# A change to a kernel

A Trainium2 kernel in raw Bass. Each change is traced through the code before it is run; then its result is given, and at the end why.

## The inputs

From the reference program:

~~~python
D_MODEL = 2048
BATCH = 1
SEQ = 256
DEPTH = 2
N_MIXERS = 2
N_HEADS = 16
HEAD_DIM = D_MODEL // N_HEADS
D_FF = 4 * D_MODEL
CONV_WIDTH = 3
Q_BLOCK = 128
N_ATTN_LAYERS = (DEPTH + 1) // 2
N_CONV_LAYERS = DEPTH // 2
N_MOD = 6
DEEPNORM_ALPHA = (2.0 * DEPTH) ** 0.25
DEEPNORM_BETA = (8.0 * DEPTH) ** -0.25
LN_EPS = 1e-5
MOD_INIT_SCALE = 0.1
kernel_name = "hybrid_stickbreak_shortconv_deepnorm_adaln"
_drawn_inputs = setup_inputs
def setup_inputs(seed: int = 0) -> dict:
    key = jax.random.key(seed)
    ks = jax.random.split(key, 20)
    d, f = D_MODEL, D_FF
    nrm = jax.random.normal
    x = nrm(ks[0], (BATCH, SEQ, d), jnp.float32)
    c = nrm(ks[1], (BATCH, d), jnp.float32)
    mod_w = nrm(ks[2], (DEPTH, d, N_MOD * d), jnp.float32) * (d ** -0.5) * MOD_INIT_SCALE
    mod_b = nrm(ks[3], (DEPTH, N_MOD * d), jnp.float32) * 0.01
    ln_g = 1.0 + 0.02 * nrm(ks[4], (DEPTH, 2, d), jnp.float32)
    ln_b = 0.02 * nrm(ks[5], (DEPTH, 2, d), jnp.float32)
    v_col_scale = jnp.concatenate([jnp.ones((2 * d,), jnp.float32),
                                   jnp.full((d,), DEEPNORM_BETA, jnp.float32)])
    attn_w_qkv = nrm(ks[6], (N_ATTN_LAYERS, d, 3 * d), jnp.float32) * (d ** -0.5) * v_col_scale
    attn_w_o = nrm(ks[7], (N_ATTN_LAYERS, d, d), jnp.float32) * (d ** -0.5) * DEEPNORM_BETA
    conv_w_in = nrm(ks[8], (N_CONV_LAYERS, d, 3 * d), jnp.float32) * (d ** -0.5)
    conv_w = nrm(ks[9], (N_CONV_LAYERS, CONV_WIDTH, d), jnp.float32) * (CONV_WIDTH ** -0.5)
    conv_b = nrm(ks[10], (N_CONV_LAYERS, d), jnp.float32) * 0.01
    conv_w_out = nrm(ks[11], (N_CONV_LAYERS, d, d), jnp.float32) * (d ** -0.5) * DEEPNORM_BETA
    mlp_w1 = nrm(ks[12], (DEPTH, d, f), jnp.float32) * (d ** -0.5) * DEEPNORM_BETA
    mlp_b1 = nrm(ks[13], (DEPTH, f), jnp.float32) * 0.01
    mlp_w2 = nrm(ks[14], (DEPTH, f, d), jnp.float32) * (f ** -0.5) * DEEPNORM_BETA
    mlp_b2 = nrm(ks[15], (DEPTH, d), jnp.float32) * 0.01
    return {"x": x, "c": c, "mod_w": mod_w, "mod_b": mod_b, "ln_g": ln_g, "ln_b": ln_b,
            "attn_w_qkv": attn_w_qkv, "attn_w_o": attn_w_o,
            "conv_w_in": conv_w_in, "conv_w": conv_w, "conv_b": conv_b, "conv_w_out": conv_w_out,
            "mlp_w1": mlp_w1, "mlp_b1": mlp_b1, "mlp_w2": mlp_w2, "mlp_b2": mlp_b2}
def setup_inputs(seed=0):
    import zlib
    import numpy as np
    out = dict(_drawn_inputs(seed))
    spreads = {}
    factors = {'mod_b': 5.646, 'conv_b': 8.0, 'mlp_b1': 8.0, 'mlp_b2': 5.372}
    for name, (base, spread) in spreads.items():
        noise = np.random.default_rng([zlib.crc32(name.encode()), seed]).standard_normal(out[name].shape)
        drawn = base * np.exp(spread * noise) if base else spread * noise
        out[name] = __import__('jax').numpy.asarray(drawn.astype(out[name].dtype))
    for name, factor in factors.items():
        out[name] = (out[name] * factor).astype(out[name].dtype)
    return out
~~~

## The kernel

This version passes the check below. Parts that the changes do not touch are left out, as marked.

~~~python
from contextlib import ExitStack
import numpy as np
import concourse.bass as bass
from concourse import mybir
F32 = mybir.dt.float32
F32R = mybir.dt.float32r
ALU = mybir.AluOpType
ACT = mybir.ActivationFunctionType
P = 128
CREDIT_RAW = 8
CREDIT_SPLIT = 4
CREDIT_BANKS = 2
# ... lines 13 to 15 left out
def build_trunk(nc, x, c, mod_w, mod_b, ln_g, ln_b, attn_w_qkv, attn_w_o,
                conv_w_in, conv_w, conv_b, conv_w_out, mlp_w1, mlp_b1, mlp_w2, mlp_b2, out):
    _, T, D = x.shape
    DEPTH = mod_w.shape[0]
    FF = mlp_w1.shape[2]
    KT = D // P
    TT = T // P
    HEADS = KT
    GC = 512
    GT = GC // P
    NCH = 8
    CK = KT // NCH
    NG = D // GC
    FC = FF // D
    SLOTS = 4
    ALPHA = (2.0 * DEPTH) ** 0.25
    EPS = 1e-5
# ... lines 33 to 41 stand in the diff
    W_MLP[1] = W_COUT + NG
    W_END = W_MLP[1] + 2 * NG * FC
    W_TAIL = [W_O, W_CIN - NG, W_COUT, W_END - NG]
    N_CHUNKS = W_END * NCH
    S_CONV = NG * FC
    S_MLP = [0, S_CONV + 2 * NG]
    U_MLP = [0, NG * FC + 3 * NG]
# ... lines 49 to 58 stand in the diff
    WT = WIDE // P
    HALVES = D // WIDE
    UNIT_ORDER = [GATE_M, SHIFT_F, SCALE_F, GATE_F, UNITS + SHIFT_M, UNITS + SCALE_M, UNITS + SHIFT_F,
                  UNITS + GATE_M, UNITS + SCALE_F, UNITS + GATE_F]
    GATES = [GATE_M, GATE_F, UNITS + GATE_M, UNITS + GATE_F]
    STARTS = QUARTERS + 1
    N_BLOCKS = STARTS + HALVES * len(UNIT_ORDER)
    PAIRS = KT // 2
    START_TILES = 2 * PAIRS
    PART_OPS = 2 * PAIRS + 1
    def start_tiles(b):
        return slice(b * GT // 2, (b + 1) * GT // 2) if b < 2 else slice((b - 1) * GT, b * GT)
# ... lines 71 to 77 left out
        return sum(not is_gate(i) for i in range(2, b + 1))
    def mods_written(b):
        return 2 * STARTS + sum(not is_gate(i) for i in range(STARTS, b + 1))
    def chained(i):
        if i < START_TILES:
            return i // PAIRS * PART_OPS + 2 * (i % PAIRS + 1)
        return 2 * PART_OPS + i - START_TILES + 1
    def tile_loaded(i):
        return 16 * sum(2 if s < START_TILES else 1 for s in range(i % RING, i + 1, RING))
# ... lines 87 to 108 stand in the diff
    def h_highs(n, t, q):
        return n * TT * NG + H_HIGH_ORDER.index((t, q)) + 1
    def h_lows(n, t, q):
# ... lines 112 to 114 left out
    for n0, n1, unit in ((N_MLP0 + 8, W_TAIL[1] * NCH + 20, UNITS + SHIFT_F),
                         (W_CIN * NCH + 8, W_COUT * NCH + 20, UNITS + SCALE_F),
                         (W_MLP[1] * NCH + 12, W_MLP[1] * NCH + 160, UNITS + GATE_F)):
        first, last, free = done, block_of(unit) * KT, 0
# ... lines 119 to 140 left out
    with ctx:
        def sb(name, shape, dt=F32):
            return ctx.enter_context(nc.sbuf_tensor(name, shape, dt))
        def sem(name):
            return ctx.enter_context(nc.semaphore(name))
        with ExitStack() as early:
            q_t = early.enter_context(nc.sbuf_tensor("q_t", [P, KT, T], F32))
            k_t = early.enter_context(nc.sbuf_tensor("k_t", [P, KT, T], F32))
            v_tok = early.enter_context(nc.sbuf_tensor("v_tok", [P, TT, D], F32))
            early.enter_context(nc.sbuf_tensor("under_res", [P, TT, D], F32))
        hid_high = sb("hid_high", [P, KT, T], F32R)
        hid_low = sb("hid_low", [P, KT, T], F32R)
        y = sb("y", [P, KT, T])
        x_t = v_tok[:, :, :].rearrange("p t d -> p (t d)").rearrange("p (k t) -> p k t", t=T)
        res = sb("res", [P, TT, D])
        h_high = sb("h_high", [P, KT, T], F32R)
        h_low = sb("h_low", [P, KT, T], F32R)
        raw = sb("raw", [P, NCH, CK, GC])
        w_high = sb("w_high", [P, SLOTS, CK, GC], F32R)
        w_low = sb("w_low", [P, SLOTS, CK, GC], F32R)
# ... lines 161 to 163 left out
        stage = sb("stage", [P, 2, GT, T])
        gated = sb("gated", [P, GT, T + 2])
        ZC = T + P
        sig_rows = stage[:, :, :, :].rearrange("p a g t -> p (a g t)")
        soft = [sig_rows[:, i * ZC:(i + 1) * ZC] for i in range(2)]
# ... lines 169 to 172 left out
        mod = sb("mod", [P, DEPTH * MODT])
        cond = sb("cond", [P, 2, KT])
        coef = sb("coef", [P, LNS - 1, 3, KT])
        coef0 = sb("coef0", [P, KT])
        ident = sb("ident", [P, P])
# ... lines 178 to 185 left out
        bank = [ctx.enter_context(nc.psum_tensor(f"bank{i}", [P, 512], F32)) for i in range(8)]
        mod_ps = bank[4]
        z_ps = [bank[0], bank[5], bank[6], bank[7]]
        o_ps = [bank[2][:, 0:T], bank[3][:, 0:T]]
        x_ps = [bank[5], bank[6], bank[7], bank[4]]
        gate_ps = [bank[6], bank[7]]
# ... lines 192 to 203 stand in the diff
        c_turned = sem("c_turned")
        small_in = sem("small_in")
        x_in = sem("x_in")
# ... lines 207 to 211 left out
        mod_in = [sem(f"mod_in{r}") for r in range(RING)]
        raw_used = sem("raw_used")
        high_done = sem("high_done")
        chunk_mult = sem("chunk_mult")
        banks_free = sem("banks_free")
        parts_out = sem("parts_out")
# ... lines 218 to 229 left out
        turned = sem("turned")
        turned_out = sem("turned_out")
        cond_act = sem("cond_act")
        cond_dve = sem("cond_dve")
        coefs = sem("coefs")
        h_act = sem("h_act")
        h0_high = sem("h0_high")
        h0_done = sem("h0_done")
        att_z, att_act, att_l = sem("att_z"), sem("att_act"), sem("att_l")
        att_sp, att_spm, att_cum = sem("att_sp"), sem("att_spm"), sem("att_cum")
        att_a, att_am, att_o = sem("att_a"), sem("att_am"), sem("att_o")
# ... lines 241 to 258 left out
        qkv_rows = attn_w_qkv[0].rearrange("(k p) n -> p k n", p=P)
# ... lines 260 to 277 left out
        y_tok = flat(y[:, :, :]).rearrange("p (t d) -> p t d", t=TT)
# ... lines 279 to 283 left out
        def cols(g):
            return slice(g * GC, (g + 1) * GC)
        def toks(t):
            return slice(t * P, (t + 1) * P)
        block = ctx.enter_context(nc.Block())
        @block.sync
# ... lines 290 to 297 stand in the diff
                    n, g = divmod(w - W_CIN, NG)
                    return cin_rows, 0, (1, 2, 0)[n] * D + g * GC
                if W_COUT <= w < W_MLP[1]:
                    return cout_rows, 0, (w - W_COUT) * GC
                layer = int(w >= W_MLP[1])
                f, g = divmod(w - W_MLP[layer], 2 * NG)
                if g < NG:
# ... lines 305 to 313 stand in the diff
                    k = k0 + CK * (n % NCH)
                    src = rows[:, k:k + CK, col:col + GC]
                sp_.wait_ge(raw_used, n + 1)
                sp_.dma_start(raw[:, n % NCH, :, :], src).then_inc(raw_in[n % NCH], 16)
            def load_tiles(i0, i1):
                for i in range(i0, i1):
                    b, k = divmod(i, KT)
                    if i >= RING:
                        sp_.wait_ge(mod_chain, chained(i - RING))
                    if b == 0:
                        part, pair = divmod(i, PAIRS)
                        part_cols = slice(part * GC // 2, (part + 1) * GC // 2)
                        for a in range(2):
                            sp_.dma_start(mod_raw[:, i % RING, a * GC:(a + 1) * GC].rearrange("p (u n) -> p u n", u=2),
                                          mod_units[:, 2 * pair + a, 0:2, part_cols]).then_inc(mod_in[i % RING], 16)
                    elif b < QUARTERS:
                        sp_.dma_start(mod_raw[:, i % RING, :].rearrange("p (a n) -> p a n", a=2),
                                      mod_units[:, k, 0:2, b * GC:(b + 1) * GC]).then_inc(mod_in[i % RING], 16)
                    else:
                        unit, half = unit_of(b + 1)
                        col = unit % UNITS * D + half * WIDE
# ... lines 335 to 352 stand in the diff
            heads0 = TILE_AT[N_HEADS] - N_HEAD_TILES
            for i in range(AHEAD):
                load_chunk(N_HEADS + AHEAD + i)
# ... lines 356 to 367 left out
        def _(pool):
# ... lines 369 to 389 left out
            def step(ins):
                n_coef[0] += 1
                ins.then_inc(coefs, 1)
                pool.wait_ge(coefs, n_coef[0])
# ... lines 394 to 414 left out
        def _(act):
# ... lines 416 to 424 left out
            for b, parts in enumerate(batches):
                row = 0 if b else KT
                for part in parts:
                    n = part.shape[0]
                    act.dma_start(vrow[row:row + n, b, :], part).then_inc(small_in, 16)
                    row += n
            act.nop().then_inc(banks_free, CREDIT_BANKS)
            act.wait_ge(c_turned, 1)
            act.activation(cond[:, 0, :], c_ps, ACT.Exp, scale=-1.0).then_inc(cond_act, 1)
            act.wait_ge(turned, 5)
            act.activation(vec[:, 0:V_CW], bank[7][:, 0:V_CW], ACT.Copy).then_inc(turned_out, 1)
            act.activation(vec[:, V_CW:V_ALL], bank[6][:, 0:V_ALL - V_CW], ACT.Copy).then_inc(turned_out, 1)
            def empty_x(b):
                g, t = divmod(b, TT)
                act.wait_ge(turned, 5 + b + 1)
                act.activation(x_t[:, GT * g:GT * (g + 1), toks(t)],
                               x_in_ps(b)[:, :].rearrange("p (k t) -> p k t", k=GT), ACT.Copy
                               ).then_inc(turned_out, 1)
            for b in range(TT):
                empty_x(b)
            def load_gate(n):
                unit = GATES[n]
                col = unit % UNITS * D
                act.dma_start(gate_row[:, :], mod_b[unit // UNITS, col:col + D].partition_broadcast(P)
                              ).then_inc(gate_in, 16)
# ... lines 450 to 452 left out
            def load_y(layer, t):
                act.dma_start(y_tok[:, t, :], mlp_b2[layer].partition_broadcast(P)).then_inc(y_in, 16)
# ... lines 455 to 459 left out
            def high(n):
                act.wait_ge(raw_in[n % NCH], n // NCH * 16 + 16)
                act.wait_ge(chunk_mult, n + 1 if n // NCH < END else n - SLOTS + 1)
                act.activation(chunk_slots(n)[0], raw[:, n % NCH], ACT.Copy).then_inc(high_done, 1)
            def highs(w, late=None, first=SLOTS):
                for j in range(first, NCH):
                    high(w * NCH + j)
                    if late and j == SLOTS:
                        late()
# ... lines 469 to 508 stand in the diff
                if n == QC:
                    load_gate(0)
            def empty(par, dst):
                act.activation(dst(0), bank[2 * par][:, :], ACT.Copy)
                act.activation(dst(1), bank[2 * par + 1][:, :], ACT.Copy).then_inc(banks_free, 1)
# ... lines 514 to 541 stand in the diff
            for s in range(2, HEADS + 2):
                if LEAD <= s < HEADS:
                    soft_log(s)
# ... lines 545 to 548 left out
                act.activation(probs[:, a % 3, :], z_ps[a % 4][:, 0:ZC], ACT.Exp).then_inc(att_a, 1)
# ... lines 550 to 553 left out
            def make_h(n, t, q):
# ... lines 555 to 560 left out
                for m in range(GT):
                    k = q * GT + m
                    ins = act.activation(turned_h(q)[:, m, :], x_ps[i % NG][:, m * P:(m + 1) * P], ACT.Identity,
                                         scale=coef[:, n, A_, k:k + 1], bias=coef[:, n, B_, k:k + 1])
# ... lines 565 to 661 left out
        def _(dve):
# ... lines 663 to 671 left out
            def add_tiles(i0, i1):
                for i in range(i0, i1):
                    b, k = divmod(i, KT)
                    rows = mod_raw[:, i % RING, :]
                    dve.wait_ge(mod_in[i % RING], tile_loaded(i))
                    if b == 0:
                        part, pair = divmod(i, PAIRS)
                        sums = [mod_acc[:, part, 0:GC], mod_acc[:, part, GC:WIDE]]
                        for a in range(2):
                            k = 2 * pair + a
                            if pair == 0:
                                dve.tensor_scalar(sums[a], rows[:, a * GC:(a + 1) * GC], cond[:, 1, k:k + 1], None,
                                                  ALU.mult).then_inc(mod_chain, 1)
                            else:
                                dve.wait_ge(mod_chain, chained(i - 1) - 1 + a)
                                dve.scalar_tensor_tensor(out=sums[a], in0=rows[:, a * GC:(a + 1) * GC],
                                                         scalar=cond[:, 1, k:k + 1], in1=sums[a],
                                                         op0=ALU.mult, op1=ALU.add).then_inc(mod_chain, 1)
                        if pair == PAIRS - 1:
                            dve.wait_ge(mod_chain, chained(i))
                            dve.tensor_tensor(sums[0], sums[0], sums[1], ALU.add).then_inc(mod_chain, 1)
                        continue
                    acc = mod_acc[:, (b + 1) % 2, :]
                    if k == 0:
                        dve.tensor_scalar(acc, rows, cond[:, 1, k:k + 1], None, ALU.mult).then_inc(mod_chain, 1)
                    else:
                        dve.wait_ge(mod_chain, chained(i - 1))
                        dve.scalar_tensor_tensor(out=acc, in0=rows, scalar=cond[:, 1, k:k + 1], in1=acc,
                                                 op0=ALU.mult, op1=ALU.add).then_inc(mod_chain, 1)
            def write_block(b):
# ... lines 702 to 707 left out
                if b < STARTS:
                    ks = start_tiles(b)
# ... lines 710 to 720 left out
                if is_gate(b):
                    dve.wait_ge(gate_in, 16 * (GATES.index(unit) + 1))
                    for i in range(2):
                        row = gate_row[:, half * WIDE + i * GC:half * WIDE + (i + 1) * GC]
                        dve.tensor_tensor(row, row, gate_ps[i][:, :], ALU.add).then_inc(gate_done, 1)
                    return
                t = unit * KT + half * WT
# ... lines 728 to 737 stand in the diff
                dve.tensor_tensor(low_, raw[:, n % NCH], high.bitcast(F32), ALU.subtract).then_inc(raw_used, 1)
            def step(n):
                low(n)
                if n in WRITE_AFTER:
                    write_block(WRITE_AFTER[n])
                add_tiles(TILE_AT[n], TILE_AT[n] + TILES_OF[n])
                if n % QC == QC - 1 and n // QC + 1 < QUARTERS:
                    low_h0(n // QC + 2)
            def steps(w, between=None, late=None, late_at=SLOTS, each=None, first=SLOTS):
                for j in range(first, SLOTS + NCH):
                    if between and j == NCH:
                        between()
                    step(w * NCH + j)
                    if late and j == late_at:
# ... lines 752 to 780 stand in the diff
                    softplus(s)
                if s == HEADS_WRITE:
# ... lines 783 to 791 left out
            def take(n, g, t):
# ... lines 793 to 798 left out
                ins = dve.scalar_tensor_tensor(out=scaled[:, t, :], in0=gate_row[:, cols(g)], scalar=1.0,
# ... lines 800 to 806 left out
                rows = res[:, t, cols(g)]
                if n % 2 == 0:
                    ins = dve.scalar_tensor_tensor(out=rows, in0=rows, scalar=ALPHA, in1=scaled[:, t, :],
                                                   op0=ALU.mult, op1=ALU.add)
                else:
                    ins = dve.tensor_tensor(rows, rows, scaled[:, t, :], ALU.add)
# ... lines 813 to 818 left out
            def variance(n, t):
                first = 5 * (n * TT + t)
# ... lines 821 to 826 left out
            def newton(n, t):
                first = 5 * (n * TT + t)
# ... lines 829 to 845 left out
            def residual(n, i):
# ... lines 847 to 850 left out
                if i < TT * HALVES:
                    ins = dve.tensor_tensor(rows, rows, g_row[:, part], ALU.mult)
                else:
                    dve.wait_ge(res_done, 2 * TT * HALVES * n + i - TT * HALVES + 1)
                    ins = dve.tensor_tensor(rows, rows, b_row[:, part], ALU.add)
# ... lines 856 to 938 left out
            def turned_conv(i):
# ... lines 940 to 959 left out
                for tap in (2, 1, 0):
                    for m in range(GT):
# ... lines 962 to 964 left out
                        src = gated[:, m, tap:tap + T]
# ... lines 966 to 969 left out
                        else:
                            ins = dve.scalar_tensor_tensor(out=yt, in0=src, scalar=vec[:, at:at + 1], in1=yt,
# ... lines 972 to 982 left out
            for t in range(TT):
# ... lines 984 to 988 left out
                for q in range(NG):
                    rows = res[:, t, cols(q)]
# ... lines 991 to 996 left out
        def _(pe):
            pe.nop().then_inc(chunk_mult, CREDIT_SPLIT)
            pe.wait_ge(consts, 5)
            pe.wait_ge(c_in, 16)
            pe.transpose(c_ps, vrow[0:KT, 0, :], ident[0:KT, 0:KT]).then_inc(c_turned, 1)
            pe.wait_ge(small_in, 16 * 7)
            rows = [KT + MODT, MODT, 2 * LNS * KT, 4 * KT, DEPTH * FF // P]
            at = [0, KT + MODT, V_LNG, 0, V_B1 - V_CW]
            for b, n in enumerate(rows):
                dst = bank[7 if b < 3 else 6]
                pe.transpose(dst[:, at[b]:at[b] + n], vrow[0:n, b, :], ident[0:n, 0:n]).then_inc(turned, 1)
            def turn_x(b):
                g, t = divmod(b, TT)
                pe.wait_ge(x_in, 16 if g == 0 else 32)
                if b >= TT:
                    pe.wait_ge(turned_out, 2 + b if b > TT else 2)
                for m in range(GT):
                    ins = pe.transpose(x_in_ps(b)[:, m * P:(m + 1) * P],
                                       res[:, t, (GT * g + m) * P:(GT * g + m + 1) * P], ident[:])
                ins.then_inc(turned, 1)
            for b in range(TT):
                turn_x(b)
            def feature_row(dsts, k, wh, wl, first, last):
                for m in range(GT):
                    c = slice(m * P, (m + 1) * P)
                    dst = dsts[m // 2][:, T * (m % 2):T * (m % 2 + 1)]
                    pe.matmul(dst, wh[:, c], h_high[:, k, :], start=first and m % 2 == 0, stop=False,
                              skip_group_check=True)
                    pe.matmul(dst, wh[:, c], h_low[:, k, :], start=False, stop=False, skip_group_check=True)
# ... lines 1026 to 1036 stand in the diff
                    for t in range(TT):
                        at = T * (m % 2) + P * t
                        ins = pe.transpose(bank[2 * par + m // 2][:, at:at + P], rows[:, t, m * P:(m + 1) * P],
                                           ident[:])
                ins.then_inc(rows_turned, 1)
            def sum_mod(b):
                pe.wait_ge(mod_chain, block_chained(b))
                acc = mod_acc[:, b % 2, :]
                if is_gate(b):
                    for i in range(2):
                        ins = pe.matmul(gate_ps[i][:, :], ones[:], acc[:, cols(i)], start=True, stop=True)
                elif b > 1:
                    if b == 2:
                        pe.wait_ge(turned_out, 2 + TT * NG)
                    for t in range(WT):
                        dst = turned_sums(b)[t // GT][:, t % GT * P:(t % GT + 1) * P]
                        ins = pe.transpose(dst, acc[:, t * P:(t + 1) * P], ident[:])
                else:
                    for t in range(WT // 2):
                        ins = pe.matmul(mod_ps[:, t:t + 1], acc[:, t * P:(t + 1) * P], ones[:, 0:1],
                                        start=True, stop=True)
                ins.then_inc(mod_sums, 1)
            def sum_after(n):
# ... lines 1060 to 1093 stand in the diff
                for j in range(NCH):
                    if ready:
                        ready(j)
                    chunk(w, par, j, range(TT), high, low).then_inc(chunk_mult, 1)
                    if hook and j == hook_at:
                        hook()
                    sum_after(w * NCH + j)
            def last_group(w, par, high, low, ready=None):
                pe.wait_ge(banks_free, w + BANK0 + 1)
# ... lines 1103 to 1125 left out
            def first_group(n):
                w = W_TAIL[n] + NG
                pe.wait_ge(banks_free, w + BANK0 + 1)
                for t in range(TT):
                    for j in range(SLOTS):
                        pe.wait_ge(h_done, h_lows(n, t, j * CK // GT))
                        ins = chunk(w, 0, j, (t,), h_high, h_low)
                        if t:
                            ins.then_inc(chunk_mult, 1)
                        elif j == SLOTS - 2:
                            turn_xn(n, 1)
                for j in range(SLOTS, NCH):
# ... lines 1138 to 1151 stand in the diff
                pe.matmul(z[:, 0:T], neg_tri[:], m[:, 0:T], start=False, stop=False, skip_group_check=True)
                pe.matmul(z[:, P:T], neg_ones[:], m[:, T:ZC], start=False, stop=False, skip_group_check=True)
                pe.matmul(z[:, T:ZC], neg_tri[:], m[:, T:ZC], start=False, stop=True,
                          skip_group_check=True).then_inc(att_cum, 1)
            def output(o):
                dst = o_ps[o % 2]
                if o == 0:
                    pe.wait_ge(banks_free, BANK0 + CREDIT_BANKS + W_O)
# ... lines 1160 to 1164 left out
                pe.matmul(dst[:, P:T], v_tok[:, 1, o * P:(o + 1) * P], probs[:, o % 3, T:ZC],
                          start=False, stop=True, skip_group_check=True).then_inc(att_o, 1)
            def heads(s):
                if LEAD <= s < HEADS:
                    scores(s)
                if 2 <= s < HEADS + 2:
# ... lines 1171 to 1182 stand in the diff
                    sum_mod(HEADS_BLOCK)
            def o_ready(j):
                pe.wait_ge(att_lo, CK * (j + 1))
# ... lines 1186 to 1237 left out
~~~

## The check

Each version is built for the chip and then run in the instruction-level simulator with its race detector on. The run must end, and the outputs must be finite and agree with the reference within bounds. A version can fail by a data race, a semaphore race, a deadlock, NaN or inf, wrong values, a read of memory that it has not written, or a refusal by the build. The simulator fills memory that was never written with NaN and refuses most reads of bytes that still belong to an earlier tile.

## Change 1, to the kernel above

~~~diff
--- before.py
+++ after.py
@@ -33,9 +33,7 @@
     ZSCALE = float(P) ** -0.5
     LNS = 2 * DEPTH
     assert DEPTH == 2 and T == 2 * P and KT == 16 and conv_w.shape[1] == 3
-    W_QK = 0
-    W_V = W_QK + 2 * NG
-    W_O = W_V + NG
+    W_O = 3 * NG
     W_MLP = [W_O + NG, 0]
     W_CIN = W_MLP[0] + 2 * NG * FC
     W_COUT = W_CIN + 3 * NG
@@ -49,10 +47,19 @@
     U_CIN = NG * FC
     TURN_AFTER = 0
     QUARTERS = KT // GT
-    PARTS = 2 * NG * QUARTERS
     PART_CH = GT // CK
-    QC = 2 * NG * PART_CH
-    BANK0 = PARTS - 2 * NG
+    QK, QKV = 2 * NG, 3 * NG
+    LEADING = 6
+    VISITS = ([(0, g, (0,)) for g in range(LEADING)] + [(0, g, (1,)) for g in range(LEADING)]
+              + [(0, g, (0, 1)) for g in range(LEADING, QKV)]
+              + [(r, g, (0, 1)) for r in range(1, QUARTERS) for g in range(QKV)])
+    CHUNKS = [(v, jj) for v, (_, _, jjs) in enumerate(VISITS) for jj in jjs]
+    LAST_CHUNK = {v: n for n, (v, _) in enumerate(CHUNKS)}
+    N_VISITS = len(VISITS)
+    QC = QKV * PART_CH
+    BANK0 = N_VISITS - W_O
+    def goes_on(v):
+        return LEADING <= v < 2 * LEADING or QKV + LEADING <= v < N_VISITS
     MODT = UNITS * KT
     RING = 5
     WIDE = 2 * GC
@@ -87,22 +94,21 @@
     def block_chained(b):
         return PART_OPS * (b + 1) if b < 2 else chained(KT * b - 1)
     AHEAD = 4
-    N_V, N_O, N_HEADS, N_MLP0 = W_V * NCH, W_O * NCH, W_O * NCH + SLOTS, W_MLP[0] * NCH
-    LEADING = 3
-    FIRST_STEP = 2 * LEADING + 1
-    TILES_FIRST = START_TILES + 2
-    def start_chunk(p, jj):
-        return LEADING * jj + p if p < LEADING else PART_CH * p + jj
+    N_O, N_HEADS, N_MLP0 = W_O * NCH, W_O * NCH + SLOTS, W_MLP[0] * NCH
+    FIRST_STEP = LEADING
+    TILES_FIRST = START_TILES
+    X_LOAD, X_TURN, X_EMPTY = 9, 12, 16
     HEAD_TILES = {s: 1 for s in range(3, 16)} | {16: 2, 17: 2, 18: 2, 19: 1}
     N_HEAD_TILES = sum(HEAD_TILES.values())
     HEADS_BLOCK, HEADS_SUM, HEADS_WRITE = 8, 12, 14
-    SUMS_AFTER = {12: 2, 27: 3, 42: 4, 58: 5, 74: 6, 90: 7, N_HEADS + 3: 9, N_HEADS + 20: 10}
-    WRITE_AFTER = {14: 2, 30: 3, 45: 4, 62: 5, 78: 6, 94: 7, N_HEADS + 7: 9, N_HEADS + 24: 10}
+    SUMS_AFTER = {20: 2, 36: 3, 51: 4, 65: 5, 80: 6, 94: 7, N_HEADS + 3: 9, N_HEADS + 20: 10}
+    WRITE_AFTER = {21: 2, 40: 3, 55: 4, 69: 5, 84: 6, 98: 7, N_HEADS + 7: 9, N_HEADS + 24: 10}
+    TWO_TILES = (10, 14, 18, 28, 38, 48, 58, 68, 78, 86)
+    def start_tile(n):
+        return PAIRS + (n - 1) * PAIRS // (LEADING - 1)
     def tiles_early(n):
-        if n < QC - 2:
-            return 2 if n >= FIRST_STEP else 0
         if n < N_O:
-            return 2 if n in (QC + 8, 2 * QC + 8) else 1
+            return 0 if n < FIRST_STEP + 1 else 2 if n in TWO_TILES else 1
         return int(n < N_HEADS + 20)
     H_HIGH_ORDER = [(0, 0), (0, 1), (0, 2), (1, 0), (1, 1), (1, 2), (0, 3), (1, 3)]
     H_LOW_ORDER = [(0, 0), (0, 1), (1, 0), (0, 2), (1, 1), (1, 2), (0, 3), (1, 3)]
@@ -192,12 +198,15 @@
         def turned_sums(b):
             return bank[4], bank[1 if b == HEADS_BLOCK else 7]
         c_ps = bank[5][:, 0:KT]
-        def start_ps(p):
-            return (bank[5], bank[6]) if p == LEADING - 1 else (bank[2 * (p % 2)], bank[2 * (p % 2) + 1])
+        def start_ps(v):
+            return bank[2 * (v % 2)], bank[2 * (v % 2) + 1]
         def x_in_ps(b):
             return bank[b] if b < TT else bank[7]
-        def h0_rows(b):
-            return stage[:, 0, b * GT // 2:(b + 1) * GT // 2] if b < 2 else stage[:, (b - 1) % 2]
+        def h0_pieces(b):
+            if b == 0:
+                return [(slice(k, k + 1), stage[:, 0, k:k + 1]) for k in range(GT // 2)]
+            return [(start_tiles(b), stage[:, 0, GT // 2:GT] if b == 1 else stage[:, (b - 1) % 2])]
+        H0_PIECES = [sum(len(h0_pieces(i)) for i in range(b + 1)) for b in range(STARTS)]
         LEAD = 3
         STEPS = HEADS + 3
         c_in = sem("c_in")
@@ -290,8 +299,6 @@
         def _(sp_):
             mod_units = mod_rows[0].rearrange("p k (u n) -> p k u n", n=D)
             def weights(w):
-                if w < W_O:
-                    return qkv_rows, 0, w * GC
                 if w < W_MLP[0]:
                     return wo_rows, 0, (w - W_O) * GC
                 if W_CIN <= w < W_COUT:
@@ -305,9 +312,10 @@
                     return w1_rows[layer], 0, f * D + g * GC
                 return w2_rows[layer], f * KT, (g - NG) * GC
             def load_chunk(n):
-                if n < N_V:
-                    part, jj = (n % LEADING, n // LEADING) if n < 2 * LEADING else divmod(n, PART_CH)
-                    g, k = part % (2 * NG), part // (2 * NG) * GT + CK * jj
+                if n < N_O:
+                    v, jj = CHUNKS[n]
+                    r, g, _ = VISITS[v]
+                    k = r * GT + CK * jj
                     src = qkv_rows[:, k:k + CK, g * GC:(g + 1) * GC]
                 else:
                     rows, k0, col = weights(n // NCH)
@@ -335,18 +343,17 @@
                         sp_.dma_start(mod_raw[:, i % RING, :], mod_rows[unit // UNITS][:, k, col:col + WIDE]
                                       ).then_inc(mod_in[i % RING], 16)
             x_rows = x[0].rearrange("(t p) d -> p t d", p=P)
-            load_tiles(0, RING)
+            load_tiles(0, PAIRS)
             sp_.dma_start(res[:, :, 0:GC], x_rows[:, :, 0:GC]).then_inc(x_in, 16)
-            load_tiles(RING, PAIRS)
             load_chunk(0)
-            load_tiles(PAIRS, PAIRS + 2)
-            for n in range(1, FIRST_STEP):
+            for n in range(1, LEADING):
+                load_tiles(start_tile(n), start_tile(n + 1))
                 load_chunk(n)
-                load_tiles(PAIRS + n + 1, PAIRS + n + 2)
-            load_tiles(START_TILES, TILES_FIRST)
-            sp_.dma_start(res[:, :, GC:D], x_rows[:, :, GC:D]).then_inc(x_in, 16)
+            load_tiles(start_tile(LEADING), START_TILES)
             for n in range(FIRST_STEP, N_HEADS + AHEAD):
                 load_chunk(n)
+                if n == X_LOAD:
+                    sp_.dma_start(res[:, :, GC:D], x_rows[:, :, GC:D]).then_inc(x_in, 16)
                 m = n - 1 if n < QC - 1 else n - AHEAD
                 if FIRST_STEP <= m and (n < QC - 1 or n >= QC - 2 + AHEAD):
                     load_tiles(TILE_AT[m], TILE_AT[m] + TILES_OF[m])
@@ -469,40 +476,60 @@
                 for j in range(SLOTS):
                     high((w + 1) * NCH + j)
                 act.wait_ge(chunk_mult, w * NCH + (CREDIT_SPLIT + NCH))
-            def part_banks(p):
-                g = p % (2 * NG)
+            def soft_log(s):
+                e = soft[s % 2]
+                act.wait_ge(att_z, s + 1)
+                if s >= 2:
+                    act.wait_ge(att_sp, s - 1)
+                act.activation(e, z_ps[s % 4][:, 0:ZC], ACT.Abs).then_inc(att_act, 1)
+                act.wait_ge(att_act, 2 * s + 1)
+                act.activation(e, e, ACT.Exp, scale=-1.0).then_inc(att_act, 1)
+                act.wait_ge(att_act, 2 * s + 2)
+                act.activation(e, e, ACT.Ln, bias=1.0).then_inc(att_l, 1)
+            def visit_banks(v):
+                r, g, _ = VISITS[v]
+                if g >= QK:
+                    rows = (v_tok if r == QUARTERS - 1 else y_tok)[:, :, cols(g - QK)]
+                    return [(start_ps(v)[t][:, :], rows[:, t, :]) for t in range(TT)]
                 rows = flat((q_t, k_t)[g // NG][:, g % NG * GT:(g % NG + 1) * GT, :])
-                return [(start_ps(p)[b][:, :], rows[:, b * 2 * T:(b + 1) * 2 * T]) for b in range(2)]
+                return [(start_ps(v)[b][:, :], rows[:, b * 2 * T:(b + 1) * 2 * T]) for b in range(2)]
+            def take_out(v):
+                act.wait_ge(chunk_mult, LAST_CHUNK[v] + 1 + CREDIT_SPLIT)
+                r, g, _ = VISITS[v]
+                for src, dst in visit_banks(v):
+                    ins = act.activation(dst, src, ACT.Copy,
+                                         scale=ZSCALE if r == QUARTERS - 1 and g < NG else 1.0)
+                ins.then_inc(parts_out if goes_on(v + 2) else banks_free, 1)
+            def put_back(v):
+                act.wait_ge(parts_out, sum(goes_on(u) for u in range(2, v + 1)))
+                for dst, src in visit_banks(v):
+                    ins = act.activation(dst, src, ACT.Copy)
+                ins.then_inc(banks_free, 1)
             def make_h0(b):
                 act.wait_ge(cond_dve, b + 4)
                 act.wait_ge(turned_out, 2 + TT * max(b, 1))
-                ks = start_tiles(b)
-                for t in range(ks.start, ks.stop):
-                    act.activation(h0_rows(b)[:, t - ks.start, :], x_t[:, t, :], ACT.Identity,
-                                   scale=coef0[:, t:t + 1], bias=mod[:, t:t + 1]).then_inc(h_act, 1)
-                act.wait_ge(h_act, ks.stop)
-                act.activation(h_high[:, ks, :], h0_rows(b), ACT.Copy).then_inc(h0_high, 1)
+                for ks, rows in h0_pieces(b):
+                    for t in range(ks.start, ks.stop):
+                        act.activation(rows[:, t - ks.start, :], x_t[:, t, :], ACT.Identity,
+                                       scale=coef0[:, t:t + 1], bias=mod[:, t:t + 1]).then_inc(h_act, 1)
+                    act.wait_ge(h_act, ks.stop)
+                    act.activation(h_high[:, ks, :], rows, ACT.Copy).then_inc(h0_high, 1)
+            visit_at = {n + SLOTS: v for v, n in LAST_CHUNK.items()}
+            high(0)
             make_h0(0)
-            for n in range(FIRST_STEP):
-                high(n)
-            make_h0(1)
-            part_at = {start_chunk(p, PART_CH - 1) + SLOTS: p for p in range(PARTS)}
-            for n in range(FIRST_STEP, N_V + SLOTS):
-                if n in part_at:
-                    p = part_at[n]
-                    act.wait_ge(chunk_mult, n - SLOTS + 1 + CREDIT_SPLIT)
-                    last = p >= PARTS - 2 * NG
-                    for src, dst in part_banks(p):
-                        ins = act.activation(dst, src, ACT.Copy,
-                                             scale=ZSCALE if last and p % (2 * NG) < NG else 1.0)
-                    ins.then_inc(banks_free if p + 2 < 2 * NG or p + 2 >= PARTS else parts_out, 1)
-                    if 2 * NG <= p + 2 < PARTS:
-                        act.wait_ge(parts_out, p + 2 - 2 * NG + 1)
-                        for dst, src in part_banks(p + 2):
-                            ins = act.activation(dst, src, ACT.Copy)
-                        ins.then_inc(banks_free, 1)
-                if 0 <= n - 10 < TT * (NG - 1):
-                    empty_x(TT + n - 10)
+            for n in range(1, N_O + SLOTS):
+                if n == N_O + SLOTS - 1:
+                    for s in range(LEAD):
+                        soft_log(s)
+                if n in visit_at:
+                    v = visit_at[n]
+                    take_out(v)
+                    if goes_on(v + 2):
+                        put_back(v + 2)
+                if n == LEADING + 2:
+                    make_h0(1)
+                if 0 <= n - X_EMPTY < TT * (NG - 1):
+                    empty_x(TT + n - X_EMPTY)
                 high(n)
                 if n % QC == QC - 1 and n // QC + 1 < QUARTERS:
                     make_h0(n // QC + 2)
@@ -514,28 +541,6 @@
             def copy_rows(par, dst):
                 act.activation(dst[:, 0, :], bank[2 * par][:, :], ACT.Copy)
                 act.activation(dst[:, 1, :], bank[2 * par + 1][:, :], ACT.Copy).then_inc(rows_done, 1)
-            def soft_log(s):
-                e = soft[s % 2]
-                act.wait_ge(att_z, s + 1)
-                if s >= 2:
-                    act.wait_ge(att_sp, s - 1)
-                act.activation(e, z_ps[s % 4][:, 0:ZC], ACT.Abs).then_inc(att_act, 1)
-                act.wait_ge(att_act, 2 * s + 1)
-                act.activation(e, e, ACT.Exp, scale=-1.0).then_inc(att_act, 1)
-                act.wait_ge(att_act, 2 * s + 2)
-                act.activation(e, e, ACT.Ln, bias=1.0).then_inc(att_l, 1)
-            for g in range(NG):
-                if g < NG - 1:
-                    highs(W_V + g)
-                else:
-                    for j in range(SLOTS, NCH):
-                        high((W_V + g) * NCH + j)
-                    for s in range(LEAD):
-                        soft_log(s)
-                    for j in range(SLOTS):
-                        high(W_O * NCH + j)
-                    act.wait_ge(chunk_mult, W_O * NCH + CREDIT_SPLIT)
-                empty(g % 2, lambda b: v_tok[:, b, g * GC:(g + 1) * GC])
             def output_high(o):
                 act.wait_ge(att_o, o + 1)
                 act.activation(h_high[:, o, :], o_ps[o % 2], ACT.Copy).then_inc(att_hi, 1)
@@ -728,10 +733,11 @@
                 dve.tensor_tensor(mod[:, t:t + WT], sums[:, 0:WT], vec[:, V_MODB + t:V_MODB + t + WT],
                                   ALU.add).then_inc(mod_done, 1)
             def low_h0(b):
-                dve.wait_ge(h0_high, b + 1)
-                hs = start_tiles(b)
-                dve.tensor_tensor(h_low[:, hs, :], h0_rows(b), h_high[:, hs, :].bitcast(F32), ALU.subtract
-                                  ).then_inc(h0_done, 1)
+                pieces = h0_pieces(b)
+                for i, (ks, rows) in enumerate(pieces):
+                    dve.wait_ge(h0_high, H0_PIECES[b] - len(pieces) + i + 1)
+                    dve.tensor_tensor(h_low[:, ks, :], rows, h_high[:, ks, :].bitcast(F32), ALU.subtract
+                                      ).then_inc(h0_done, 1)
             def low(n):
                 dve.wait_ge(high_done, n + 1)
                 high, low_ = chunk_slots(n)
@@ -752,29 +758,29 @@
                         late()
                     if each:
                         each(j - SLOTS)
-            add_tiles(0, PAIRS + 1)
+            add_tiles(0, PAIRS)
             write_block(0)
-            add_tiles(PAIRS + 1, PAIRS + 2)
+            low(0)
             low_h0(0)
-            low(0)
-            for n in range(1, FIRST_STEP):
-                add_tiles(PAIRS + n + 1, PAIRS + n + 2)
+            for n in range(1, LEADING):
+                add_tiles(start_tile(n), start_tile(n + 1))
                 low(n)
+            add_tiles(start_tile(LEADING), START_TILES)
+            step(LEADING)
             write_block(1)
-            add_tiles(START_TILES, TILES_FIRST - 1)
+            step(LEADING + 1)
             low_h0(1)
-            add_tiles(TILES_FIRST - 1, TILES_FIRST)
-            for n in range(FIRST_STEP, N_V + SLOTS):
+            for n in range(LEADING + 2, N_O + SLOTS - 1):
                 step(n)
-            for g in range(NG - 1):
-                steps(W_V + g)
             def softplus(s):
                 dve.wait_ge(att_l, s + 1)
                 if s >= 3:
                     dve.wait_ge(att_cum, s - 2)
                 dve.scalar_tensor_tensor(out=sp[s % 3], in0=z_ps[s % 4][:, 0:ZC], scalar=0.0,
                                          in1=soft[s % 2], op0=ALU.max, op1=ALU.add).then_inc(att_sp, 1)
-            steps(W_O - 1, lambda: [softplus(s) for s in range(LEAD)])
+            for s in range(LEAD):
+                softplus(s)
+            step(N_O + SLOTS - 1)
             head_tile = TILE_AT[N_HEADS] - N_HEAD_TILES
             for s in range(LEAD, STEPS + 1):
                 if s < HEADS:
@@ -1026,11 +1032,11 @@
                     ins = pe.matmul(dst, wl[:, c], h_high[:, k, :], start=False, stop=last,
                                     skip_group_check=True)
                 return ins
-            def token_row(par, t, k, wh, wl, high, low):
+            def token_row(par, t, k, wh, wl, high, low, first, last):
                 dst, c = bank[2 * par + t][:, :], slice(t * P, (t + 1) * P)
-                pe.matmul(dst, high[:, k, c], wh, start=k == 0, stop=False, skip_group_check=True)
+                pe.matmul(dst, high[:, k, c], wh, start=first, stop=False, skip_group_check=True)
                 pe.matmul(dst, high[:, k, c], wl, start=False, stop=False, skip_group_check=True)
-                return pe.matmul(dst, low[:, k, c], wh, start=False, stop=k == KT - 1, skip_group_check=True)
+                return pe.matmul(dst, low[:, k, c], wh, start=False, stop=last, skip_group_check=True)
             def turn(u, par, rows):
                 pe.wait_ge(rows_done, u + 1)
                 for m in range(GT):
@@ -1060,34 +1066,50 @@
                 if n in SUMS_AFTER:
                     sum_mod(SUMS_AFTER[n])
             pe.wait_ge(consts, 6)
-            def start_rows(p, jj):
-                r, n = p // (2 * NG), start_chunk(p, jj)
-                pe.wait_ge(h0_done, r + 2 if r or jj else 1)
+            def scores(s):
+                z = z_ps[s % 4]
+                if s >= 4:
+                    pe.wait_ge(att_a, s - 3)
+                pe.matmul(z[:, 0:T], k_t[:, s, 0:P], q_t[:, s, :], start=True, stop=False,
+                          skip_group_check=True)
+                pe.matmul(z[:, T:ZC], k_t[:, s, P:T], q_t[:, s, P:T], start=False, stop=True,
+                          skip_group_check=True).then_inc(att_z, 1)
+            def lead_scores():
+                pe.wait_ge(banks_free, BANK0 + CREDIT_BANKS + W_O - 1)
+                for s in range(LEAD):
+                    scores(s)
+            sum_mod(0)
+            for n, (v, jj) in enumerate(CHUNKS):
+                r, g, jjs = VISITS[v]
+                if jj == jjs[0]:
+                    pe.wait_ge(banks_free, v + 1)
                 pe.wait_ge(raw_used, CREDIT_RAW + n + 1)
+                wh, wl = w_high[:, n % SLOTS], w_low[:, n % SLOTS]
                 for kk in range(CK):
                     k = CK * jj + kk
-                    ins = feature_row(start_ps(p), r * GT + k, w_high[:, n % SLOTS, kk, :], w_low[:, n % SLOTS, kk, :],
-                                      p < 2 * NG and k == 0, k == GT - 1)
+                    pe.wait_ge(h0_done, k + 1 if r == 0 and jj == 0 else H0_PIECES[r + 1])
+                    begins, ends = r == 0 and k == 0, k == GT - 1
+                    if g < QK:
+                        ins = feature_row(start_ps(v), r * GT + k, wh[:, kk, :], wl[:, kk, :], begins, ends)
+                    else:
+                        for t in range(TT):
+                            ins = token_row(v % 2, t, r * GT + k, wh[:, kk, :], wl[:, kk, :], h_high, h_low,
+                                            begins, ends)
                 ins.then_inc(chunk_mult, 1)
+                if n == LEADING - 2:
+                    sum_mod(1)
                 sum_after(n)
-                if 0 <= n - 2 * LEADING < TT * (NG - 1):
-                    turn_x(TT + n - 2 * LEADING)
-            sum_mod(0)
-            for p in range(LEADING):
-                start_rows(p, 0)
-            sum_mod(1)
-            for p in range(LEADING):
-                start_rows(p, 1)
-            for p in range(LEADING, PARTS):
-                pe.wait_ge(banks_free, p + 1)
-                for jj in range(PART_CH):
-                    start_rows(p, jj)
+                if 0 <= n - X_TURN < TT * (NG - 1):
+                    turn_x(TT + n - X_TURN)
+                if n == N_O - 2:
+                    lead_scores()
             def chunk(w, par, j, tiles, high, low):
                 pe.wait_ge(raw_used, w * NCH + CREDIT_RAW + j + 1)
                 wh, wl = chunk_slots(w * NCH + j)
                 for kk in range(CK):
                     for t in tiles:
-                        ins = token_row(par, t, CK * j + kk, wh[:, kk, :], wl[:, kk, :], high, low)
+                        k = CK * j + kk
+                        ins = token_row(par, t, k, wh[:, kk, :], wl[:, kk, :], high, low, k == 0, k == KT - 1)
                 return ins
             def group(w, par, high, low, ready=None, hook=None, hook_at=TURN_AFTER):
                 pe.wait_ge(banks_free, w + BANK0 + 1)
@@ -1138,14 +1160,6 @@
                     pe.wait_ge(h_done, h_lows(n, 1, j * CK // GT))
                     chunk(w, 0, j, range(TT), h_high, h_low).then_inc(chunk_mult, 1)
                     sum_after(w * NCH + j)
-            def scores(s):
-                z = z_ps[s % 4]
-                if s >= 4:
-                    pe.wait_ge(att_a, s - 3)
-                pe.matmul(z[:, 0:T], k_t[:, s, 0:P], q_t[:, s, :], start=True, stop=False,
-                          skip_group_check=True)
-                pe.matmul(z[:, T:ZC], k_t[:, s, P:T], q_t[:, s, P:T], start=False, stop=True,
-                          skip_group_check=True).then_inc(att_z, 1)
             def sums(a):
                 z, m = z_ps[a % 4], sp[a % 3]
                 pe.wait_ge(att_spm, a + 1)
@@ -1171,12 +1185,6 @@
                     sums(s - 2)
                 if s >= 3:
                     output(s - 3)
-            def lead_scores():
-                pe.wait_ge(banks_free, BANK0 + CREDIT_BANKS + W_O - 1)
-                for s in range(LEAD):
-                    scores(s)
-            for g in range(NG):
-                group(W_V + g, g % 2, h_high, h_low, None, lead_scores if g == NG - 1 else None, SLOTS - 1)
             for s in range(2, STEPS - 2):
                 heads(s)
                 if s == HEADS_SUM:
~~~

### Trace

1. The hunks in order:
   - Constants: `W_QK`, `W_V` and `PARTS` go. `VISITS`, `CHUNKS` and `goes_on` arrive; `QC` and `BANK0` are redefined.
   - Schedule: `FIRST_STEP`, `TILES_FIRST`, `SUMS_AFTER`, `WRITE_AFTER`, `TWO_TILES`, `start_tile` and `tiles_early`.
   - `start_ps` now uses banks 0 to 3 only. `h0_pieces` splits h0 part 0 in two (`stage`, `h0_high`, `h0_done`).
   - SP: chunk sources from `CHUNKS`, start tiles reordered, x load at chunk 9.
   - ACT: `take_out` and `put_back` (`parts_out`, `banks_free`, `y_tok`, `v_tok`, `q_t`, `k_t`), `make_h0`, and `soft_log` moved.
   - DVE: `low_h0` by pieces, new prologue, steps to `N_O + SLOTS - 1`.
   - PE: one chunk loop, `token_row` with `first`/`last`, `lead_scores` inside the loop.

2. Counts. With `NG` 4, `QKV` 12 and `LEADING` 6, the visits are 6+6+6+36 = 54. The chunks are 6+6+12+72 = 96, which equals `N_O` = 12*8. `BANK0` = 54-12 = 42. Visit v waits `banks_free` v+1, that is 2 credits plus visits 0..v-2 emptied. Group w=12 waits 12+42+1 = 55, which continues as visit 54. This agrees.

3. Are partial sums returned to the right bank with the bits set? Visit 6 (g 0, chunk 1) uses banks 0 and 1. `put_back(6)` follows `take_out(4)`, the same parity, and waits `parts_out` 1. Its rows were saved by `take_out(0)`. A middle trip, v=18, reads what visit 6 saved. The last, v=53, follows `take_out(51)`. By the Trainium skill's PSUM page, a matmul without the clearing flag adds where an earlier matmul left the bit set, and ACT writes do not change the bit. Visits 0 and 1 set all 512 columns of banks 0..3, and `begins` is false for k=2. Closed.

4. Can x transposes in banks 0 and 1 be overwritten by visit 0? Chunk 0 waits `h0_done` 1, which follows `make_h0(0)` and its `turned_out` 4, hence both `empty_x`. Closed by `act.wait_ge(turned_out, 2 + TT * max(b, 1))`.

5. h0 pieces: `H0_PIECES` = [2,3,4,5,6]. Chunk 0 waits 1 then 2, chunks with r=0, jj=1 wait 3, and r=3 waits 6. `low_h0(1)` waits `h0_high` 3. `make_h0(3)` rewrites `stage[:,0]` at n=47, after `high(47)` saw chunk 43, which waited `h0_done` 4. Closed.

6. Does the start hang? DVE does tiles 0..7, `write_block(0)`, `low(0)`, `low_h0(0)`. ACT does `high(0)` before `make_h0(0)`, so both can proceed. `start_tile(1..6)` = 8,9,11,12,14,16, in step on SP and DVE. `sum_mod(1)` after chunk 4 needs tile 15, added before `low(5)`. Chunk 4 needs `take_out(2)` at ACT n=6. ACT reaches `make_h0(1)` at n=8, after `take_out(4)`. DVE runs `step(6)`, `write_block(1)`, `step(7)`, `low_h0(1)`, and `high(7)` precedes n=8. No cycle.

7. x in the middle: `turn_x(2..7)` follow chunks 12..17, and `empty_x(2..7)` run at ACT n=16..21. `sum_mod(2)` after chunk 20 waits `turned_out` 10, reached at n=21; that step needs chunk 17 only. Closed.

8. V storage: r<3 partials go to `y_tok`, the last into `v_tok`, which aliases `x_t`. The last `x_t` read is `make_h0(4)` at n=71 on ACT; visits with r=3 begin at chunk 72 and their `take_out` is on ACT later. Closed.

9. Lead scores: after chunk 94, `lead_scores` waits `banks_free` 42+2+12-1 = 55, so visits 0..52 are out. Visit 53 holds banks 2 and 3, while scores 0..2 use banks 0, 5 and 6. `take_out(52)` is at n=97, before `soft_log` at n=99. `soft_log(2)` waits `att_sp` 1, given by `softplus(0)` after DVE step 98. Step 98's `write_block(7)` needs the sum after chunk 94. No cycle.

10. Do the modulation tiles reach each sum? `tiles_early` gives 0 for n<7, then 1 per step, 2 in `TWO_TILES`. With 16 start tiles, the count after step n is 16 + (n-6) + doubles so far.
   - Block 2 needs 32 tiles: step 19 gives 16+13+3 = 32, and the sum is after chunk 20.
   - Block 3 needs 48: step 34. Block 4 needs 64: step 48. Block 5 needs 80: step 63.
   - Block 6 needs 96: step 78. Block 7 needs 112: step 92, and the sum is after chunk 94.

   `mod_acc` reuse also holds: tile 48 is first written at step 35, after `write_block(2)` at 21. These close.

11. The later sums keep their old positions, so the total must be compared.
   - Before: `TILES_FIRST` = 18; steps 7..13 at 2 give 14; steps 14..95 are 82 plus 2 doubles (24 and 40), giving 84. Total at `N_O`: 116.
   - After: 16, plus steps 7..95 = 89, plus 10 doubles. Total at `N_O`: 115.

   The unchanged parts add 4 (steps 96..99), 20 (`HEAD_TILES`) and 20 (steps 100..119, from `int(n < N_HEADS + 20)`). Before: 160. After: 159.

12. Does one tile fewer matter? Block 8 needs tile 127: head tiles start at 119, one per s from 3, so tile 127 comes at s=11, while PE sums after s=12. It is met. Block 9 needs tile 143, now at step 104, while the sum is after chunk 103. `low(104)` needs `high(104)`, which needs only chunk 100 multiplied, so nothing printed closes a cycle there.

13. Block 10: `N_HEADS + 20: 10` makes PE, after chunk 120, execute `pe.wait_ge(mod_chain, block_chained(10))`, which is `chained(159)`. The 160th tile, index 159, must be added. The early schedule ends at step 119 with tile 158. The next tile range begins at `N_MLP0 + 8` = 16*8+8 = 136, from `first ... = done`. So tile 159 is due no earlier than DVE step 136.

14. Can DVE reach step 136? `WRITE_AFTER` has `N_HEADS + 24: 10`, so in step 124 DVE enters `write_block(10)`, which takes the sums that PE has not formed. Even without that, `low(125)` needs `high(125)`, whose slot needs chunk 121, and PE stands after chunk 120. PE waits for tile 159, and DVE waits for PE: a cycle. The lines that build `TILE_AT` are partly left out; the printed range start and the old exact total of 160 support this reading.

15. Weighing: banks, bits, h0 pieces and the early schedule close. The off-by-one in `TWO_TILES` leaves block 10 one tile short when its sum is demanded, on every schedule. The forecast is a hang in the attention output projection; a builder assertion in the omitted scheduling lines is the less likely alternative.

Verdict before the run: it deadlocks (chance of passing: 7 in 100).

### Result

The version read memory that it had not written, or went out of bounds.

~~~text
RuntimeError: Attempt to read data for sbuf tensor v_tok (id: 8) accessed memory that's potentially conflicting with
  - y (line 149, 
~~~

## Trying a fix

The cut message says that a read through `v_tok` meets bytes belonging to `y`. The `early` tensors are released before `hid_high`, `hid_low`, `y` and `res` are allocated, so `y` lies on `v_tok`, hence on `x_t`. `visit_banks` stores V rounds 0 to 2 in `y_tok`. At n=21 group 8 overwrites `x_t` tiles 0, 1, 8 and 9; `make_h0(3)` still reads tile 8 at n=47. Step 8 dated only round 3. A repair needs storage whose former contents are dead: token 0 fits tiles 0 to 7; token 1 of rounds 0 and 1 fits tiles 12 to 15 of `h_high` and `h_low`, unwritten until n=71; round 2 fits `v_tok`. An early F32 tensor over these avoids extra SBUF. Step 13's missing tile 159 also needs mending.

~~~diff
--- before.py
+++ after.py
@@ -104,5 +104,5 @@
     SUMS_AFTER = {20: 2, 36: 3, 51: 4, 65: 5, 80: 6, 94: 7, N_HEADS + 3: 9, N_HEADS + 20: 10}
     WRITE_AFTER = {21: 2, 40: 3, 55: 4, 69: 5, 84: 6, 98: 7, N_HEADS + 7: 9, N_HEADS + 24: 10}
-    TWO_TILES = (10, 14, 18, 28, 38, 48, 58, 68, 78, 86)
+    TWO_TILES = (10, 14, 18, 28, 38, 48, 58, 68, 78, 86, 90)
     def start_tile(n):
         return PAIRS + (n - 1) * PAIRS // (LEADING - 1)
@@ -155,4 +155,5 @@
             v_tok = early.enter_context(nc.sbuf_tensor("v_tok", [P, TT, D], F32))
             early.enter_context(nc.sbuf_tensor("under_res", [P, TT, D], F32))
+            v_part = early.enter_context(nc.sbuf_tensor("v_part", [P, 2, KT * T], F32))
         hid_high = sb("hid_high", [P, KT, T], F32R)
         hid_low = sb("hid_low", [P, KT, T], F32R)
@@ -487,9 +488,12 @@
                 act.wait_ge(att_act, 2 * s + 2)
                 act.activation(e, e, ACT.Ln, bias=1.0).then_inc(att_l, 1)
-            def visit_banks(v):
-                r, g, _ = VISITS[v]
+            def visit_banks(v, saved):
+                g = VISITS[v][1]
                 if g >= QK:
-                    rows = (v_tok if r == QUARTERS - 1 else y_tok)[:, :, cols(g - QK)]
-                    return [(start_ps(v)[t][:, :], rows[:, t, :]) for t in range(TT)]
+                    i = g - QK
+                    at = (KT - GT) * T + i % 2 * GC
+                    rows = [v_tok[:, 0, cols(i)],
+                            v_tok[:, 1, cols(i)] if saved >= 2 else v_part[:, i // 2, at:at + GC]]
+                    return [(start_ps(v)[t][:, :], rows[t]) for t in range(TT)]
                 rows = flat((q_t, k_t)[g // NG][:, g % NG * GT:(g % NG + 1) * GT, :])
                 return [(start_ps(v)[b][:, :], rows[:, b * 2 * T:(b + 1) * 2 * T]) for b in range(2)]
@@ -497,5 +501,5 @@
                 act.wait_ge(chunk_mult, LAST_CHUNK[v] + 1 + CREDIT_SPLIT)
                 r, g, _ = VISITS[v]
-                for src, dst in visit_banks(v):
+                for src, dst in visit_banks(v, r):
                     ins = act.activation(dst, src, ACT.Copy,
                                          scale=ZSCALE if r == QUARTERS - 1 and g < NG else 1.0)
@@ -503,5 +507,5 @@
             def put_back(v):
                 act.wait_ge(parts_out, sum(goes_on(u) for u in range(2, v + 1)))
-                for dst, src in visit_banks(v):
+                for dst, src in visit_banks(v, VISITS[v][0] - 1):
                     ins = act.activation(dst, src, ACT.Copy)
                 ins.then_inc(banks_free, 1)
~~~

Round 1 is restored by n=71, before `make_h0(4)` overwrites the borrowed tiles. Round 2 reaches `v_tok` tiles 8 to 11 at n=69 and 71, and tiles 12 to 15 from n=73, after their last reads. The double tile at step 90 restores 116 tiles at `N_O` and 160 at step 119. The overlay lies within storage allocated later. Remaining risks are a left-out user of `h_high` or `h_low`, and a synchronization fault beyond n=47 that the refused read hid. Chance of passing: 70 in 100.

The patched version passed the check.

The pass confirms the new V storage, which cures the fault: every partial now goes where the old contents are dead or not yet written. The patch adds no wait, and the round-major order stays. The tile added at step 90 was never run alone, and the hang that it is meant to prevent rests on left-out lines that build `TILE_AT`. The patched version was not run on a chip.

## Why change 1 failed

The rule comes from the printed allocations: bytes shared through a released tensor may be rewritten only after the last read of their old contents, under whichever name. Before the change, V was computed in a separate pass after all of h0 and copied once to `v_tok`, so no V sum met a live `x_t`.

A chip would be affected too: h0 would be formed from V sums instead of x, giving wrong values (not run).

The trace in hindsight. Step 8 went wrong. It recorded that r<3 partials "go to `y_tok`", then tested only the r=3 write to `v_tok` against `x_t`. It took `y` and `v_tok` to have separate bytes. The printed `with ExitStack() as early:` block, closed before `y = sb("y", [P, KT, T])`, with `under_res` as a spacer and equal sizes, shows the overlap.

Steps 10 to 12 recount correctly, and step 11's 159 against 160 is sound. The patched version adds 90 to `TWO_TILES`, which restores 160, so it lacks that shortfall. The hang of steps 13 and 14 was not shown by any run: part of the tile schedule is left out, and the refused read stopped the run with another fault. Step 15's ranking therefore fails too, because a fault that the printed lines settle was missed.

To carry over. When a change parks data in a buffer allocated after an `ExitStack` of tensors was released, lay its byte range over the released tensors and over every view of them. Then compare the first new write with the last read of the old contents.
